# A change to a kernel

A Trainium2 kernel in raw Bass. Each change is traced through the code before it is run; then its result is given, and at the end why.

## The inputs

From the reference program:

~~~python
D_MODEL = 1024
BATCH = 1
SEQ = 512
DEPTH = 1
CHUNK = 64
N_LEFT_CHUNKS = 8
BAND = (N_LEFT_CHUNKS + 1) * CHUNK
A_HEADS = 8
A_HEAD_DIM = 64
A_WIDTH = A_HEADS * A_HEAD_DIM
REL_CLIP = 256
B_HEADS = 8
B_HEAD_DIM = 64
B_WIDTH = B_HEADS * B_HEAD_DIM
IDX_HEADS = 8
IDX_DIM = 32
TOPK_MAX = 256
Q_BLOCK = 128
ROPE_THETA = 500000.0
ROT_DIM_B = B_HEAD_DIM // 4
ROT_DIM_IDX = IDX_DIM // 4
EPS = 1e-6
NEG = -1e30
SPLIT_SIZES = (
    A_WIDTH, A_WIDTH, A_WIDTH, A_WIDTH,
    B_WIDTH, B_HEAD_DIM, B_HEAD_DIM, B_WIDTH,
    IDX_HEADS * IDX_DIM, IDX_DIM, IDX_HEADS,
    D_MODEL, D_MODEL,
)
IN_WIDTH = sum(SPLIT_SIZES)
DEPTH_2 = 2
N_MIXERS = 2
N_A_LAYERS = (DEPTH_2 + 1) // 2
N_B_LAYERS = DEPTH_2 // 2
HG_HEADS = 6
HG_KDIM = 128
HG_VDIM = 128
HG_CHUNK = 64
HG_F = HG_HEADS * HG_KDIM
HG_V = HG_HEADS * HG_VDIM
MLA_HEADS = 6
MLA_Q_LORA = 384
MLA_KV_LORA = 256
MLA_NOPE = 128
MLA_ROPE = 64
MLA_QK = MLA_NOPE + MLA_ROPE
MLA_VDIM = 128
ROPE_THETA_2 = 10000.0
MIX_W = 768
def setup_inputs(seed=0):
    out = dict(first_inputs(seed))
    for name, value in second_inputs(seed + 1).items():
        if name != "x":
            out[name + "_2"] = value
    return out
def setup_inputs(seed=0):
    import zlib
    import numpy as np
    out = dict(_drawn_inputs(seed))
    spreads = {}
    factors = {'norm_gain': 3.452,
     'b_merge': 8.0,
     'rel_bias': 5.569,
     'mix_norm_g_2': 3.402,
     'ffn_norm_g_2': 2.84,
     'mem_norm_g_2': 8.0,
     'mem_q_norm_g_2': 8.0,
     'mem_k_norm_g_2': 8.0,
     'conv_b_2': 2.913,
     'hg_lb_logits_2': 2.902,
     'hg_out_norm_g_2': 4.622,
     'mla_qa_norm_g_2': 8.0,
     'mla_kva_norm_g_2': 8.0,
     'mla_q_norm_g_2': 8.0,
     'mla_k_norm_g_2': 8.0}
    for name, (base, spread) in spreads.items():
        noise = np.random.default_rng([zlib.crc32(name.encode()), seed]).standard_normal(out[name].shape)
        drawn = base * np.exp(spread * noise) if base else spread * noise
        out[name] = __import__('jax').numpy.asarray(drawn.astype(out[name].dtype))
    for name, factor in factors.items():
        out[name] = (out[name] * factor).astype(out[name].dtype)
    return out
~~~

## The kernel

This version passes the check below. Parts that the changes do not touch are left out, as marked.

~~~python
import itertools
from contextlib import ExitStack
import numpy as np
import concourse.bass as bass
from concourse import mybir
F32 = mybir.dt.float32
F32R = mybir.dt.float32r
I32 = mybir.dt.int32
I8 = mybir.dt.int8
ALU = mybir.AluOpType
ACT = mybir.ActivationFunctionType
P = 128
TOK = 512
NT = TOK // P
D = 1024
KD = D // P
# ... lines 17 to 22 left out
DH = 64
NHEAD = 8
# ... lines 25 to 31 left out
RING = 4
SPLIT = 2
# ... lines 34 to 46 left out
        self.slabs, self.banks, self.kts, self.empties = slabs, banks, kts, empties
        self.done = slabs[-1] + 1
# ... lines 49 to 51 left out
    jobs, emptied, place, before, n, u, at_ = {}, [], [], [], 0, 0, 0
# ... lines 53 to 135 left out
JOBS, EMPTIED, PLACE, BEFORE, NSLAB = plan_stream()
NSLAB += SPLIT
HALVED = [1] + list(range(JOBS["mk01"].slabs[0], JOBS["qm00"].slabs[0] + 1)) + [JOBS["wo02"].slabs[0]]
# ... lines 139 to 157 left out
HEADS, GROUPS = plan_heads()
def spread_of(name):
    return HEADS[name][0] - 2 * (name[:2] in ("ho", "kn"))
def rooted(q):
    return q - (q > 5)
SCALED = [f"{g}{k}" for g in ("ga", "gb", "za", "zb") for k in range(KD if g[0] == "z" else 4)]
# ... lines 164 to 169 stand in the diff
WO0 = [6, 7, 0, 1, 2, 3, 4, 5]
_t1 = 6.28125
_t2 = float(np.round((2 * np.pi - _t1) * 2 ** 20) / 2 ** 20)
TURN = (_t1, _t2, float(2 * np.pi - _t1 - _t2))
HALFTURN = 3.1415925
ROUND = 12582912.0
def build(nc, stream, xt_in, memt_in, pars, convp, consts, rope_tabs, toep, masks8, resets, cz_in, pos_in, out):
    with ExitStack() as ctx:
        BASE = 16512
        KB = 1024
        def at(name, shape, kb, dt=F32):
            return nc.alloc_sbuf_tensor_at(name, shape, dt, offset=BASE + int(kb * KB))
        def bank(name):
            return ctx.enter_context(nc.psum_tensor(name, [P, TOK], F32))
        def sem(name):
            return ctx.enter_context(nc.semaphore(name))
# ... lines 186 to 188 left out
        RAW = at("RAW", [P, RING, SLAB], 48)
        WH = at("WH", [P, SPLIT, SLAB], 64, F32R)
        WL = at("WL", [P, SPLIT, SLAB], 72, F32R)
# ... lines 192 to 202 left out
        TMP = at("TMP", [P, 2, TOK], 110)
# ... lines 204 to 208 left out
        A0 = 115
        QA = at("QA", [P, 4, TOK], A0 + 0)
        KA = at("KA", [P, 4, TOK], A0 + 8)
        VA = at("VA", [P, NT, 512], A0 + 16)
        QB = at("QB", [P, 4, TOK], A0 + 24)
# ... lines 214 to 220 left out
        KBT = at("KBT", [P, TOK], A0 + 58)
        COSB = at("COSB", [P, TOK], A0 + 60)
        SINB = at("SINB", [P, TOK], A0 + 62)
        PT2 = at("PT2", [P, 2, TOK], A0 + 60)
        VB = at("VB", [P, NT, DH], A0 + 64)
# ... lines 226 to 233 stand in the diff
        YAL = at("YAL", [P, 4, TOK], A0 + 8, F32R)
        YBL = at("YBL", [P, 4, TOK], A0 + 16, F32R)
        YBH = at("YBH", [P, 4, TOK], A0 + 24, F32R)
        MH = at("MH", [P, KD, TOK], A0 + 32, F32R)
        ML = at("ML", [P, KD, TOK], A0 + 48, F32R)
# ... lines 239 to 246 left out
        YH = at("YH", [P, KD, TOK], A0 + 0, F32R)
        YL = at("YL", [P, KD, TOK], A0 + 16, F32R)
        HB = at("HB", [P, HG, TOK], A0 + 0)
# ... lines 250 to 291 left out
        YLM = at("YLM", [P, 2, TOK], A0 + 68, F32R)
# ... lines 293 to 295 left out
        HALF = [slice(0, DH), slice(DH, P)]
# ... lines 297 to 300 left out
        SC = [bank(f"SC{i}") for i in range(2)]
        TB = bank("TB")
        OB = bank("OB")
        DB = [DBS[:, i, :] for i in range(4)] + [TB[:, :]]
        RB = [TB, OB]
        RH = [RS, SB[:, 1, :]]
# ... lines 307 to 311 left out
        def square_at(idx):
            if idx < KN0:
                return SQ[:, idx % 2, :]
            return (SQ[:, 0, :], SQ[:, 1, :], PB[:, 0, :], PB[:, 1, :])[(idx - KN0) % 4]
        GAIN2 = LBC[:, 8:16]
        GAINQK = LBC[:, 1:2]
# ... lines 318 to 323 stand in the diff
            c = COLS[name][0] + i
            return PAR[:, c:c + 1]
        raw_in = [sem(f"raw_in{i}") for i in range(RING)]
        hi_done = sem("hi_done")
        lo_done = sem("lo_done")
        hi_half = sem("hi_half")
# ... lines 330 to 332 left out
        dve_emptied = sem("dve_emptied")
# ... lines 334 to 365 left out
        qn_sum = sem("qn_sum")
        vb_turned = sem("vb_turned")
        acc_done = sem("acc_done")
        xh_done = sem("xh_done")
        xl_done = sem("xl_done")
        kb_high = sem("kb_high")
# ... lines 372 to 377 stand in the diff
        sum_made = sem("sum_made")
        x_back = sem("x_back")
        squared = sem("squared")
        scaled = sem("scaled")
        rot_done = sem("rot_done")
        turn_clear = sem("turn_clear")
        qb_turned = sem("qb_turned")
        roped = sem("roped")
# ... lines 386 to 456 left out
        def flipped(s):
            if s["kind"] == "m0":
                return TB[:, :].rearrange("p (e w) -> p e w", e=2), PT[:, 0, :].rearrange("p (e w) -> p e w", e=2)
            pt = (PT2 if s["kind"] in "ab" else PT3) if s["g"] // 2 % 2 else PT
            return DBS[:, 0:2, 0:s["w"]], pt[:, :, 0:s["w"]]
        def steps_a():
            for p in range(4):
                for i in range(NT):
                    for e in range(2):
# ... lines 466 to 472 stand in the diff
                                   kind="a", grp=p)
        def steps_b():
            for p in range(4):
                for i in range(NT):
                    for e in range(2):
                        r, h = slice(DH * e, DH * e + DH), 2 * p + e
                        w = P * (i + 1)
                        off = {1: 0, 2: 256, 3: 640}.get(i, 0)
                        q = QS[:, h, P * i:P * i + P]
                        yield dict(qk=[(q, KBH[:, 0:w]), (q, KBL[:, 0:w])], w=w,
                                   bias=CHB if i == 0 else MB[:, off:off + w],
                                   v=[VB[:, s, :] for s in range(i + 1)],
                                   bank=OUT2[p % 2], o=OUT2[p % 2][r, P * i:P * i + P], first=(i == 0 and e == 0), last=(i == NT - 1 and e == 1),
                                   kind="b", grp=p)
        def steps_m(l):
            for p in range(2):
                for i in range(NT):
                    for e in range(2):
                        r = slice(DH * e, DH * e + DH)
# ... lines 492 to 494 left out
                        qk = [(stack[:, P * i:P * i + P], k[:, h, :]) for k in k_parts]
                        yield dict(rq=RQM[:, c:c + 1], both=RQM[:, c - e:c - e + 2], qk=qk, w=MEM,
                                   bias=CZ[:, 0:MEM],
                                   v=[MVT[l][:, s, DH * h:DH * h + DH] for s in range(2)],
                                   bank=MOUT[l][p], o=MOUT[l][p][r, P * i:P * i + P], first=(i == 0 and e == 0), last=(i == NT - 1 and e == 1),
                                   kind=f"m{l}", grp=p)
        def steps_l():
            for j in range(0, MLH, 2):
                for i in range(NT):
                    for e in range(2):
# ... lines 505 to 507 left out
                        yield dict(rq=HR[:, GROUPS["qn"][0] % 2, c, :],
# ... lines 509 to 514 left out
                                   kind="l", grp=h)
# ... lines 516 to 524 left out
        for name, it in (("ab", list(steps_a()) + list(steps_b())), ("m0", list(steps_m(0))),
                         ("lm", list(steps_lm()))):
# ... lines 527 to 544 left out
        def _(sp):
# ... lines 546 to 551 left out
            for j in range(2, RING):
                sp.dma_start(RAW[:, j, :], stream[j]).then_inc(raw_in[j], 16)
            for i, t in enumerate((COSI, SINI, COSB, SINB)):
# ... lines 555 to 557 left out
            with sp.Fori(1, NSLAB // RING) as it:
                for j in range(RING):
                    sp.wait_ge(lo_done, it * RING + (j - RING + 1))
                    sp.dma_start(RAW[:, j, :], stream[bass.ds(it * RING + j, 1)].rearrange("o p n -> (o p) n")
                                 ).then_inc(raw_in[j], 16)
            for n in range(NSLAB // RING * RING, NSLAB):
                sp.wait_ge(lo_done, n - RING + 1)
                sp.dma_start(RAW[:, n % RING, :], stream[n]).then_inc(raw_in[n % RING], 16)
            for m in range(KD):
                sp.wait_ge(dve_emptied, EMPTIED[JOBS[f"dn1{m}"].banks[0]][1])
                sp.dma_start(out[m], X[:, m, :]).then_inc(out_done, 16)
            sp.wait_ge(out_done, 16 * KD)
        @block.gpsimd
        def _(pool):
            def low(j, n):
                s = j % SPLIT
                pool.wait_ge(hi_done, n + 1)
                nc.gpsimd.tensor_tensor(WL[:, s, :], RAW[:, j, :], WH[:, s, :].bitcast(F32),
# ... lines 576 to 581 stand in the diff
                    for j in range(RING):
                        low(j, it * RING + j)
                for n in range(b * RING, end):
                    low(n % RING, n)
            def low_in_halves(n):
                a, b = slice(0, SLAB // 2), slice(SLAB // 2, SLAB)
                pool.wait_ge(hi_half, HALVED.index(n) + 1)
                nc.gpsimd.tensor_tensor(WL[:, n % SPLIT, a], RAW[:, n % RING, a], WH[:, n % SPLIT, a].bitcast(F32),
                                        ALU.subtract).then_inc(lo_half, 1)
                pool.wait_ge(hi_done, n + 1)
# ... lines 592 to 601 stand in the diff
            lows(HALVED[-2] + 1, s0 + 1)
            pool.wait_ge(decays_ready, 1)
            pool.wait_ge(exp_done, segments["m0"][-1][1]["g"] + 1)
            for h in range(HG):
                b = HB[:, h, :]
                for l in range(8):
# ... lines 608 to 610 left out
                    elif h:
                        pool.wait_ge(lv_x, 9 * h - 2 * (l == 0))
                    if l < 7:
# ... lines 614 to 617 left out
                        nc.gpsimd.tensor_tensor(ev[:, :, 1, :], bv[:, :, 1, :], ref, ALU.subtract)
                        nc.gpsimd.tensor_tensor(ev[:, :, 0, :], ref, bv[:, :, 0, :], ALU.subtract).then_inc(lv_e, 1)
                    else:
                        bv = b.rearrange("p (n m) -> p n m", m=P)
                        nc.gpsimd.tensor_tensor(e.rearrange("p (n m) -> p n m", m=P),
                                                bv[:, :, P - 1:P].broadcast_to([P, NT, P]), bv, ALU.subtract).then_inc(lv_e, 1)
                    if h and l == 7:
                        low((s0 + h + 1) % RING, s0 + h + 1)
                    if h == 1 and l == 1:
                        pool.wait_ge(lv_w, 10)
                        low((s0 + 1) % RING, s0 + 1)
            n = JOBS["wo02"].slabs[0]
            low((n - 1) % RING, n - 1)
            low_in_halves(n)
            def rope_key_low(h):
                pool.wait_ge(kr_high, h + 1)
                nc.gpsimd.tensor_tensor(KRL[:, h, :], KRD[:, h, :], KRH[:, h, :].bitcast(F32), ALU.subtract).then_inc(kr_low, 1)
            lows(n + 1, JOBS["uqn0"].slabs[0])
# ... lines 636 to 644 left out
        def _(pe):
            mm = nc.tensor.matmul
            def wait_empty(u):
                if BEFORE[u] is not None:
                    who, c = EMPTIED[BEFORE[u]]
                    pe.wait_ge(act_emptied if who == "act" else dve_emptied, c)
# ... lines 651 to 653 left out
            def feature_tiles(name, hi, lo, n=TOK, xready=None, inputs=None):
# ... lines 655 to 658 left out
                for k in range(job.kts):
                    sl = job.slabs[k // 8]
                    s, c = sl % SPLIT, slice(P * (k % 8), P * (k % 8) + P)
                    if sl in HALVED and k % 8 == 0:
                        pe.wait_ge(lo_half, HALVED.index(sl) + 1)
                    elif k % 8 == 0 or sl in HALVED and k % 8 == 4:
                        pe.wait_ge(lo_done, sl + 1)
                    if xready is not None:
                        pe.wait_ge(xl_done, xready + k + 1)
# ... lines 668 to 678 left out
            def packed_tiles(name, operands, part=None):
# ... lines 680 to 683 left out
                for a, (hi, lo) in enumerate(operands):
                    wait_empty(job.banks[a])
# ... lines 686 to 700 left out
            def token_tiles(name, hi, lo, n, tiles=NT, xready=None, part=None):
                job = JOBS[name]
                per = job.kts // len(job.slabs)
                for j, sl in enumerate(job.slabs):
                    s = sl % SPLIT
                    for kk in range(per):
                        k = j * per + kk
                        if sl in HALVED and kk == 0:
                            pe.wait_ge(lo_half, HALVED.index(sl) + 1)
                        elif kk == (per // 2 if sl in HALVED else 0):
                            pe.wait_ge(lo_done, sl + 1)
                        if xready is not None:
                            pe.wait_ge(xl_done, xready + k + 1)
                        for t in range(tiles):
                            if k == 0:
                                wait_empty(job.banks[t])
# ... lines 717 to 737 left out
            def spread(o, src):
                for t in range(src.shape[-1] // P):
                    last = nc.tensor.transpose(o[:, P * t:P * t + P], src[:, P * t:P * t + P], IDENT)
# ... lines 741 to 753 left out
            def attention(seg, banks_read, beside=None, pieces=lambda k: 2 * (k >= 2), third=(), turned=()):
                n, twos, late = len(seg), seg[0][0]["kind"] == "a", seg[0][0]["kind"] == "m1"
                def values_of(pair):
                    pe.wait_ge(pt_done, pair[0]["g"] // 2 + 1)
                    if pair[0]["first"] and pair[1]["left"]:
                        pe.wait_ge(o_out, pair[1]["left"])
                    nv = len(pair[0]["v"])
                    _, pt = flipped(pair[0])
                    for t in range(nv):
                        for e, s in enumerate(pair):
# ... lines 764 to 767 left out
                for k in range(n + 3 + late):
                    if k < n:
                        pair = seg[k]
                        if pair[0]["scored"] and "rq" in pair[0]:
                            pe.wait_ge(score_read, pair[0]["scored"] - SCALED0)
                        elif pair[0]["scored"]:
# ... lines 774 to 779 stand in the diff
                        if pair[0]["kind"] == "m1":
                            pe.wait_ge(mk_low, 4)
                            pe.wait_ge(qm_low, 4)
                        if pair[0]["kind"] == "l" and pair[0]["first"]:
                            pe.wait_ge(kr_low, pair[1]["grp"] + 1)
                            pe.wait_ge(qr_low, pair[1]["grp"] + 1)
                        parts = range(len(pair[0]["qk"]))
                        for a, s in ([(a, s) for s in pair for a in parts] if pair[0]["kind"] == "m1" else itertools.product(parts, pair)):
                            last = mm(s["score"][:, 0:s["w"]], *s["qk"][a], start=(a == 0), stop=(a == len(s["qk"]) - 1))
                            if a == len(s["qk"]) - 1:
# ... lines 790 to 798 left out
                    if 2 <= k < n + 2:
                        pair = seg[k - 2]
                        if pair[0]["g"]:
                            pe.wait_ge(pt_done, pair[0]["g"] // 2)
                        tb, _ = flipped(pair[0])
                        for wait in turned if k == 2 else ():
                            pe.wait_ge(*wait)
                        for e, s in enumerate(pair):
# ... lines 807 to 810 left out
            def rotate(r, mat, src, ready):
                pe.wait_ge(*ready)
                if r >= 2:
                    pe.wait_ge(roped, r - 1 if r < 8 else r)
                mm(RB[r % 2 if r < 8 else 0][:, :], mat, src, start=True, stop=True).then_inc(rot_done, 1)
# ... lines 816 to 832 left out
            def head_spread(name, bank_=None):
# ... lines 834 to 839 left out
                src = HB[:, int(name[2]), :] if group[:2] == "ho" else RH[q % 2]
                if group == "mk":
                    c = slice(MEM * (q % 2), MEM * (q % 2) + MEM)
                    bank_, src = (SC[1], OB)[q // 2][:, c], RH[q // 2][:, c]
                spread(bank_ if bank_ is not None else (SC[1], OB)[q % 2], src[:, 0:n]).then_inc(hs_rb, 1)
# ... lines 845 to 850 left out
            for k, _ in enumerate(feature_tiles("iq1", xh, xl)):
                if k == 6:
# ... lines 853 to 857 left out
                    last.then_inc(vb_turned, 1)
            norm_spread(0)
            feature_job("ikb", xh, xl)
            pe.wait_ge(vb_turned, 2)
# ... lines 862 to 869 left out
            pe.wait_ge(roped, 4)
# ... lines 871 to 885 left out
            pe.wait_ge(*emptied("ka3", dve_emptied))
            pe.wait_ge(*emptied("va"))
# ... lines 888 to 985 left out
            first, second = (feature_tiles(f"wo0{k}", lambda j: YH[:, WO0[j], :],
# ... lines 987 to 1145 left out
            pe.wait_ge(roped, 12)
# ... lines 1147 to 1160 left out
        def _(act):
            A = nc.scalar.activation
            split_next = [0]
            def high(n, turn=0, turns=0):
                if n >= SPLIT:
                    act.wait_ge(slab_used, turn * turns + (n - SPLIT + 1))
                act.wait_ge(raw_in[n % RING], turn * (16 * turns // RING) + 16 * (n // RING + 1))
                if n in HALVED:
                    A(WH[:, n % SPLIT, 0:SLAB // 2], RAW[:, n % RING, 0:SLAB // 2], ACT.Copy).then_inc(hi_half, 1)
                    A(WH[:, n % SPLIT, SLAB // 2:], RAW[:, n % RING, SLAB // 2:], ACT.Copy).then_inc(hi_done, 1)
                else:
                    A(WH[:, n % SPLIT, :], RAW[:, n % RING, :], ACT.Copy).then_inc(hi_done, 1)
# ... lines 1173 to 1180 left out
            def job_ready(name):
                split_past(name)
                act.wait_ge(slab_used, JOBS[name].done)
# ... lines 1184 to 1186 left out
            def norm_squares(ni, src, ready, n=TOK, tiles=range(KD)):
                for k in tiles:
# ... lines 1189 to 1191 left out
                    A(SQ[:, k % 2, 0:n] if k else PB[:, 0, 0:n], src(k), ACT.Square).then_inc(sq_done, 1)
# ... lines 1193 to 1201 left out
            def late_tile(k, dk, b, gain, final=None):
# ... lines 1203 to 1209 left out
                A(flat(X[:, dk, :]), DB[b][:, :], ACT.Copy).then_inc(x_back, 1)
            def head_square(idx, src, n=TOK):
# ... lines 1212 to 1217 left out
                A(square_at(idx)[:, 0:n], src, ACT.Square).then_inc(hs_sq, 1)
# ... lines 1219 to 1227 left out
            def attention(seg, after=None, ending=None, outputs=False):
                n = len(seg)
                def high_out(pair):
                    for s in pair:
                        if s["last"]:
                            act.wait_ge(pv_done, s["g"] // 2 + 1)
                            A(YH1[:, s["grp"] + 6 * (s["kind"] == "m1"), :], s["bank"][:, :], ACT.Copy).then_inc(o_high, 1)
                for k in range(n + 1):
# ... lines 1236 to 1247 left out
                    if k >= 1:
# ... lines 1249 to 1254 left out
                        A(pt, tb, ACT.Copy).then_inc(pt_done, 1)
# ... lines 1256 to 1279 left out
            A(SQ[0:72, 1, :], DB[JOBS["vbiw"].bank()][0:72, :], ACT.Copy).then_inc(act_emptied, 1)
# ... lines 1281 to 1284 left out
            act.wait_ge(vb_turned, 1)
# ... lines 1286 to 1290 left out
            last.then_inc(vb_turned, 1)
# ... lines 1292 to 1294 left out
            for a in range(P // IDXD):
                A(IK[IDXD * a:IDXD * a + IDXD, :], both[DH:DH + IDXD, :], ACT.Copy)
            for half in HALF:
                last = A(KBT[half, :], both[0:DH, :], ACT.Copy)
# ... lines 1299 to 1302 left out
            for i in range(1, NT):
                w = P * (i + 1)
                for h in range(IDXH):
# ... lines 1306 to 1309 left out
                    n += 1
                    if n in (4, 8):
                        split_past(f"qa{n // 4 + 1}")
                    elif n % 4 == 0:
                        split_past(f"ka{n // 4 - 3}")
            act.wait_ge(roped, 4)
# ... lines 1316 to 1324 stand in the diff
                else:
                    split_past("va")
# ... lines 1327 to 1332 stand in the diff
                for to, at_ in ((DH * h, DH * h + 8), (DH * h + 8, DH * h)):
                    act.dma_start(QBT[to:to + 8, :, :], QB[at_:at_ + 8, :, :]).then_inc(qb_turned, 16)
            def scaled_evac(name, *args, **kw):
                split_past(name)
                act.wait_ge(xscaled, SCALED.index(name) + 1)
                evac(name, *args, **kw)
            def query_high(p):
                act.wait_ge(roped, 5 + p)
                for e, r in enumerate(HALF):
# ... lines 1342 to 1357 stand in the diff
            scaled_evac("za7", ZA[:, 7, :], ACT.Identity, bias=col("bm0", 7))
            act.wait_ge(act_emptied, EMPTIED[JOBS["za7"].banks[0]][1])
            act.wait_ge(pv_done, segments["ab"][-1][0]["g"] // 2 + 1)
            for a in range(2):
                act.dma_start(MRAW[a][:, :, :], memt_in[:, 4 * a:4 * a + 4, :]).then_inc(mem_in, 16)
# ... lines 1363 to 1392 left out
            def memory_squares(l):
                for k in range(2):
                    act.wait_ge(dve_emptied, EMPTIED[JOBS[f"mk{l}{k}"].banks[0]][1])
# ... lines 1396 to 1410 left out
            act.wait_ge(act_emptied, EMPTIED[JOBS["qm01"].banks[0]][1])
            for k in range(2):
                head_square(HEADS[f"qm0{k}"][1][0], QM[:, k, :])
            for k in range(HG):
# ... lines 1415 to 1422 left out
                if k in (1, 2):
                    A(QMS0[HALF[k - 1], k - 1:4:2, :], QM[HALF[k - 1], :, :], ACT.Copy).then_inc(qm0_high, 1)
                if k in (3, 4):
                    act.wait_ge(hs_done, HEADS["mk01"][0] + 1)
                    for half in (HALF[k - 3], HALF[4 - k]):
                        A(MKH0[half, k - 3:4:2, :], MKT[0][HALF[k - 3], :, :], ACT.Copy).then_inc(mk0_high, 1)
            for k in range(HG):
                if k == 4:
                    split_past("hq0")
                act.wait_ge(act_emptied, EMPTIED[JOBS[f"hf{k}"].banks[0]][1])
# ... lines 1433 to 1441 left out
            def next_slab(s):
# ... lines 1443 to 1447 left out
                if s["g"] % 2 and k == 3:
                    act.wait_ge(slab_used, JOBS["hv0"].done)
# ... lines 1450 to 1458 left out
            act.wait_ge(slab_used, JOBS["hv1"].done)
            values(1, (0, 1))
            act.wait_ge(act_emptied, EMPTIED[JOBS["hv1"].banks[1]][1])
# ... lines 1462 to 1464 left out
            def head_out(h):
                act.wait_ge(ho_mm, h + 1)
                A(HQ[:, h, :], OB[:, :], ACT.Copy).then_inc(ho_out, 1)
# ... lines 1468 to 1470 left out
            def square(use, src):
                if use >= 2:
                    act.wait_ge(hs_ss, HEADS[f"ho{use - 2}"][1][0] + 1)
                A(TMP[:, use % 2, :], src, ACT.Square).then_inc(hs_sq, 1)
            def output_high(h, bank_):
                act.wait_ge(out_made, h + 1)
                A(YH[:, h, :], bank_, ACT.Copy).then_inc(yh_made, 1)
# ... lines 1478 to 1515 left out
            def tail(l, ni):
# ... lines 1517 to 1522 left out
                with act.Fori(0, FF // 2) as it:
                    for jj in range(2):
# ... lines 1525 to 1533 left out
                        act.wait_ge(dve_emptied, it * 4 + (EMPTIED[u0 + 2 * jj][1]))
# ... lines 1535 to 1550 left out
            def evacuated(name, t=0):
                act.wait_ge(act_emptied, EMPTIED[JOBS[name].banks[t]][1])
# ... lines 1553 to 1646 left out
        def _(dve):
# ... lines 1648 to 1665 left out
            def first_scaled(name):
                dve.wait_ge(slab_used, JOBS[name].done)
                b = DB[JOBS[name].bank()]
                V.tensor_tensor(b, b, ROOT0[:, :], ALU.mult).then_inc(xscaled, 1)
            def first_out(name, dst, scale=1.0):
                dve.wait_ge(slab_used, JOBS[name].done)
                V.scalar_tensor_tensor(dst, DB[JOBS[name].bank()], scale, ROOT0[:, :], ALU.mult, ALU.mult).then_inc(dve_emptied, 1)
# ... lines 1673 to 1679 left out
            def rope(r, x, cos, sin, turned, ready):
                dve.wait_ge(*ready)
                if r:
                    dve.wait_ge(roped, r)
                link(V.tensor_tensor(TMP[:, 0, :], turned, sin, ALU.mult))
                link(V.tensor_tensor(x, x, cos, ALU.mult))
                V.tensor_tensor(x, x, TMP[:, 0, :], ALU.add).then_inc(roped, 1)
            def late_low(k, dk, b, gain, sums=((SC[1], SQ),)):
                dve.wait_ge(x_back, k + 1)
                V.scalar_tensor_tensor(flat(XL[:, dk, :]), DB[b], gain, flat(XH[:, dk, :]).bitcast(F32), ALU.mult, ALU.subtract
                                       ).then_inc(dve_emptied, 1)
# ... lines 1691 to 1712 left out
            def group_out(s):
                dve.wait_ge(pv_done, s["g"] // 2 + 1)
                p, src = s["grp"], s["bank"][:, :]
                if s["kind"] in "ab":
# ... lines 1717 to 1719 left out
                    src = TMP[:, 0, :]
# ... lines 1721 to 1723 left out
                else:
                    t = p + 6 * (s["kind"] == "m1")
                    dve.wait_ge(o_high, LATENT_OUT[t] - 10)
                    V.tensor_tensor(YL1[:, t, :], src, YH1[:, t, :].bitcast(F32), ALU.subtract).then_inc(o_out, 1)
# ... lines 1728 to 1730 left out
                low = YLM[:, p, :] if s["kind"] == "m0" else lo[:, t, :]
                V.tensor_tensor(low, src, hi[:, t, :].bitcast(F32), ALU.subtract).then_inc(o_out, 1)
                if src is not s["bank"]:
                    dve.wait_ge(o_out, s["group"] + 1)
            def attention(seg, beside=None, keep=False, between=None):
# ... lines 1736 to 1746 left out
                for k in range(n + 4 + late):
# ... lines 1748 to 1751 left out
                    if k < n:
                        for s in seg[k]:
                            g = s["g"]
                            if s["kind"] == "a" and s["first"]:
                                dve.wait_ge(toep_in[s["grp"] % 2], 16 * (1 + s["grp"] // 2))
                            dve.wait_ge(qk_done, seg[k][1]["g"] + 1 if s["kind"] == "m1" else g + 1)
# ... lines 1758 to 1786 left out
            for k in range(KD):
                dve.wait_ge(x_in[k], 16)
                dve.wait_ge(xh_done, k + 1)
                V.scalar_tensor_tensor(XL[:, k, :], X[:, k, :], col("norm_gain", k), XH[:, k, :].bitcast(F32), ALU.mult,
                                       ALU.subtract).then_inc(xl_done, 1)
# ... lines 1792 to 1802 left out
            V.tensor_tensor(LBC[:, 12:18], lg[2], mx, ALU.subtract).then_inc(lb_e, 1)
# ... lines 1804 to 1827 left out
            first_out("qa1", QA[:, 1, :], DH ** -0.5)
            n, off = 0, 0
            for i in range(1, NT):
                w = P * (i + 1)
                sc = MB[:, off:off + w]
                for h in range(IDXH):
# ... lines 1834 to 1841 left out
                    if n in (4, 8):
                        first_out(f"qa{n // 4 + 1}", QA[:, n // 4 + 1, :], DH ** -0.5)
                    elif n % 4 == 0:
                        first_out(f"ka{n // 4 - 3}", KA[:, n // 4 - 3, :])
                off += w
            dve.wait_ge(iacc_done, n)
            def selection():
                off = 0
                for i in range(1, NT):
# ... lines 1851 to 1853 left out
                    for _ in range(TOPK // 8):
                        link(V.max(MX8[:, :], sc))
                        link(V.match_replace(sc, MX8[:, :], sc, TAKEN))
                        yield
                    link(V.tensor_scalar(sc, sc, 0.5 * (TAKEN + BARRED), NEG, ALU.is_gt, ALU.mult))
                    off += w
            chosen = selection()
            for _ in range(40):
# ... lines 1862 to 1869 stand in the diff
                if k and k % 4 == 0:
                    first_scaled(f"za{k // 4 - 1}")
# ... lines 1872 to 1881 stand in the diff
            for k in range(KD):
                first_scaled(f"zb{k}")
                j = JOBS[f"pab{k}"]
                dve.wait_ge(slab_used, j.done)
                dve.wait_ge(za_gate, k + 1)
                V.tensor_tensor(TMP[:, 0, :], DB[j.bank()][:, :], ZA[:, k, :], ALU.mult).then_inc(dve_emptied, 1)
                dve.wait_ge(act_emptied, EMPTIED[JOBS[f"zb{k}"].banks[0]][1])
                V.tensor_tensor(TMP[:, 1, :], DB[j.bank(1)][:, :], SQ[:, k % 2, :], ALU.mult).then_inc(dve_emptied, 1)
                dve.wait_ge(dve_emptied, EMPTIED[j.banks[1]][1])
# ... lines 1891 to 1898 left out
            for k in range(KD):
                j = JOBS[f"o1_{k}"]
                dve.wait_ge(slab_used, j.done)
                V.tensor_tensor(DB[j.bank()], DB[j.bank()], X[:, k, :], ALU.add).then_inc(sum_made, 1)
                for a in range(3 * k, min(3 * k + 3, 2 * KD)):
                    l, t = a // KD, a % KD
                    c = slice(MEM * l, MEM * l + MEM)
                    dve.wait_ge(xh_done, XLB[1] + a + 1)
                    V.scalar_tensor_tensor(MXL[:, t, c], memory(t), col(f"mem{l}", t), MXH[:, t, c].bitcast(F32), ALU.mult,
                                           ALU.subtract).then_inc(xl_done, 1)
# ... lines 1909 to 1921 left out
            def memory_keys(l):
                for k in range(2):
                    j = JOBS[f"mk{l}{k}"]
                    dve.wait_ge(slab_used, j.done)
                    V.tensor_tensor(MKT[l][:, k, :], DB[j.bank()][:, 0:MEM], ROOTM[:, :], ALU.mult).then_inc(dve_emptied, 1)
# ... lines 1927 to 1935 left out
            for src, dst in ((24, RS), (20, TMP[:, 0, :])):
                V.tensor_copy(dst[:, 0:TOK].rearrange("p (t n) -> p t n", n=P),
                              ST[:, src:src + 4].rearrange("p (t o) -> p t o", o=1).broadcast_to([P, NT, P])).then_inc(rs_ready, 1)
# ... lines 1939 to 1948 left out
            def root_scaled(name):
                dve.wait_ge(slab_used, JOBS[name].done)
# ... lines 1951 to 1977 left out
            for e, r in enumerate(HALF):
                dve.wait_ge(qm0_high, e + 1)
                for p in range(2):
                    V.tensor_tensor(QMS0[HALF[1 - e], 2 * p + e, :], QM[r, p, :], QMS0[r, 2 * p + e, :].bitcast(F32),
                                    ALU.subtract).then_inc(qm0_low, 1)
            root_scaled("hf5")
            for e, r in enumerate(HALF):
                dve.wait_ge(mk0_high, 2 * e + 2)
                for half in HALF:
                    V.tensor_tensor(MKL0[half, e:4:2, :], MKT[0][r, :, :], MKH0[r, e:4:2, :].bitcast(F32),
                                    ALU.subtract).then_inc(mk0_low, 1)
# ... lines 1989 to 2003 left out
            def gate(h):
                dve.wait_ge(hg_tanh, h + 1)
                V.scalar_tensor_tensor(HGT[:, h, :], HGT[:, h, :], 1.0, DB[JOBS[f"hg{h}"].bank()], ALU.add, ALU.mult
                                       ).then_inc(dve_emptied, 1)
            def output_made(h, bank_):
                dve.wait_ge(hs_rb, spread_of(f"ho{h}") + 1)
                link(V.scalar_tensor_tensor(bank_, HQ[:, h, :], LBC[:, 0:1], bank_, ALU.mult, ALU.mult))
                dve.wait_ge(dve_emptied, EMPTIED[JOBS[f"hg{h}"].banks[0]][1])
                V.tensor_tensor(bank_, bank_, HGT[:, h, :], ALU.mult).then_inc(out_made, 1)
            def output_gated(h):
                dve.wait_ge(hs_sq, HEADS[f"ho{h}"][1][0] + 1)
                dve.wait_ge(dve_emptied, EMPTIED[JOBS[f"hg{h}"].banks[0]][1])
                link(V.scalar_tensor_tensor(HQ[:, h, :], HQ[:, h, :], LBC[:, 0:1], HGT[:, h, :], ALU.mult, ALU.mult))
            def output_low(h, bank_):
                dve.wait_ge(yh_made, h + 1)
                V.tensor_tensor(YL[:, YLSLOT[h], :], bank_, YH[:, h, :].bitcast(F32), ALU.subtract).then_inc(hs_done, 1)
# ... lines 2020 to 2119 left out
            def tail(l, ni, gain):
# ... lines 2121 to 2135 left out
                with dve.Fori(0, FF // 2) as it:
                    for jj in range(2):
                        pair = it * 2 + (base + jj)
# ... lines 2139 to 2249 left out
            def keys(*heads):
# ... lines 2251 to 2279 left out
def host_layout(inputs):
# ... lines 2281 to 2284 left out
    qa, ka, va, ga, qb, kb, vb, gb, iq, ik, iw, za, zb = (w_in[:, o[i]:o[i + 1]] for i in range(13))
# ... lines 2286 to 2296 left out
    def token(name, w):
        t, slabs = tiles(w), JOBS[name].slabs
# ... lines 2299 to 2411 left out
    return dict(stream=stream, xt=xt, memt=memt, pars=pars, convp=convp, consts=consts, rope=rope_tabs,
                toep=toep, masks8=masks8, resets=resets, cz=cz, pos=f["positions_2"][0].astype(np.int32))
# ... lines 2414 to 2427 left out
~~~

## The check

Each version is built for the chip and then run in the instruction-level simulator with its race detector on. The run must end, and the outputs must be finite and agree with the reference within bounds. A version can fail by a data race, a semaphore race, a deadlock, NaN or inf, wrong values, a read of memory that it has not written, or a refusal by the build. The simulator fills memory that was never written with NaN and refuses most reads of bytes that still belong to an earlier tile.

## Change 1, to the kernel above

~~~diff
--- before.py
+++ after.py
@@ -164,6 +164,7 @@
 SPREAD_AT = [(4, 4), (5, 4), (5, 6)]
 GATE_AT = {0: [1, 2, 4, 5, 7, 7], 5: [0, 1, 1, 2, 2, 3, 4, 5]}
 CROSSED = {(0, 1): 0, (1, 2): 1, (2, 3): 2, (0, 2): 3, (1, 3): 4, (0, 3): 5}
+KEY_ORDER = [0, 2, 1, 3]
 YLSLOT = [0, 6, 2, 3, 4, 5]
 LATENT_OUT = [11, 12, 14, 15, 16, 17, 13, 18]
 WO1 = [0, 1, 6, 2, 3, 4, 5, 7]
@@ -226,8 +227,11 @@
         IW = at("IW", [P, NT, IDXH], A0 + 65)
         MB = at("MB", [P, 1152], A0 + 66)
         ZA = at("ZA", [P, KD, TOK], A0 + 71)
-        QBT = at("QBT", [P, 4, TOK], A0 + 71)
+        QBT = at("QBT", [P, 4, TOK], 100)
         QS = at("QS", [P, NHEAD, TOK], 0, F32R)
+        QAL = at("QAL", [P, 4, TOK], A0 + 0, F32R)
+        KAS = at("KAS", [P, NHEAD, TOK], A0 + 0, F32R)
+        KAL = at("KAL", [P, NHEAD, TOK], A0 + 71, F32R)
         KBH = at("KBH", [P, TOK], A0 + 56, F32R)
         KBL = at("KBL", [P, TOK], A0 + 90, F32R)
         YAH = at("YAH", [P, 4, TOK], A0 + 0, F32R)
@@ -318,6 +322,10 @@
         GAINM = [LBC[:, 2 + l:3 + l] for l in range(2)]
         def memory(k):
             return MRAW[k // 4][:, k % 4, :]
+        def key_high(p, e):
+            return KAS[:, 2 * KEY_ORDER.index(p) + e, :]
+        def key_low(p, e):
+            return KAL[:, 2 * p + e, :]
         def flat(t):
             return t if len(t.shape) == 2 else t.rearrange("p o n -> p (o n)")
         def col(name, i=0):
@@ -372,6 +380,13 @@
         kb_low = sem("kb_low")
         qs_high = sem("qs_high")
         qs_low = sem("qs_low")
+        qa_high = sem("qa_high")
+        qa_low = sem("qa_low")
+        qa_in = sem("qa_in")
+        ka_high = sem("ka_high")
+        ka_in = sem("ka_in")
+        ka_low = sem("ka_low")
+        ka_moved = sem("ka_moved")
         x_again = sem("x_again")
         rscaled = sem("rscaled")
         root_sq = sem("root_sq")
@@ -466,7 +481,8 @@
                         r = slice(DH * e, DH * e + DH)
                         w = P * (i + 1)
                         h = 2 * p + e
-                        yield dict(qk=[(QA[r, p, P * i:P * i + P], KA[r, p, 0:w])], w=w,
+                        q = QS[:, h, P * i:P * i + P]
+                        yield dict(qk=[(q, key_high(p, e)[:, 0:w]), (q, key_low(p, e)[:, 0:w])], w=w,
                                    bias=TP[:, p % 2, e, TOK - w:TOK],
                                    v=[VA[:, s, DH * h:DH * h + DH] for s in range(i + 1)],
                                    bank=OUT2[p % 2], o=OUT2[p % 2][r, P * i:P * i + P], first=(i == 0 and e == 0), last=(i == NT - 1 and e == 1),
@@ -576,6 +592,10 @@
                                         ALU.subtract).then_inc(lo_done, 1)
             def lows(first, end):
                 a, b = -(-first // RING), end // RING
+                if b <= a:
+                    for n in range(first, end):
+                        low(n % RING, n)
+                    return
                 for n in range(first, a * RING):
                     low(n % RING, n)
                 with pool.Fori(a, b) as it:
@@ -592,10 +612,33 @@
                 nc.gpsimd.tensor_tensor(WL[:, n % SPLIT, b], RAW[:, n % RING, b], WH[:, n % SPLIT, b].bitcast(F32),
                                         ALU.subtract).then_inc(lo_done, 1)
             s0 = JOBS["hg0"].slabs[0]
-            nc.gpsimd.memset(QBT[:, :, :], 0.0).then_inc(turn_clear, 1)
             low(0, 0)
             low_in_halves(1)
-            lows(2, JOBS["za7"].done + SPLIT)
+            def query_rest(p):
+                pool.wait_ge(qa_high, p + 1)
+                nc.gpsimd.tensor_tensor(QAL[:, p, :], QA[:, p, :], QS[:, 2 * p, :].bitcast(F32),
+                                        ALU.subtract).then_inc(qa_low, 1)
+            def key_rest(p):
+                pool.wait_ge(ka_high, KEY_ORDER.index(p) + 1)
+                nc.gpsimd.tensor_tensor(key_low(p, 0), KA[:, p, :], key_high(p, 0).bitcast(F32),
+                                        ALU.subtract).then_inc(ka_low, 1)
+            n = JOBS["va"].slabs[0] + 1
+            lows(2, n)
+            for p in range(4):
+                low((n + p) % RING, n + p)
+                query_rest(p)
+            pool.wait_ge(vb_turned, 1)
+            pool.wait_ge(roped, 4)
+            nc.gpsimd.memset(QBT[:, :, :], 0.0).then_inc(turn_clear, 1)
+            m = JOBS["ga0"].slabs[0] + 1
+            lows(n + 4, m)
+            for p in KEY_ORDER[:2]:
+                key_rest(p)
+            for p in KEY_ORDER[2:]:
+                low(m % RING, m)
+                m += 1
+                key_rest(p)
+            lows(m, JOBS["za7"].done + SPLIT)
             lows(JOBS["za7"].done + SPLIT, HALVED[1])
             for n in HALVED[1:-1]:
                 low_in_halves(n)
@@ -774,6 +817,9 @@
                             pe.wait_ge(bm_done, pair[0]["scored"])
                         for wait in third if k == 2 else ():
                             pe.wait_ge(*wait)
+                        if pair[0]["kind"] == "a" and k == 0:
+                            pe.wait_ge(qa_in, 48)
+                            pe.wait_ge(ka_in, 32)
                         if pair[0]["kind"] == "b" and pair[0]["first"]:
                             pe.wait_ge(kb_low, 1)
                             pe.wait_ge(qs_low, 2 * pair[0]["grp"] + 2)
@@ -1316,9 +1362,28 @@
             for p in range(2):
                 act.dma_start(TP[:, p, :, :], toep[p]).then_inc(toep_in[p], 16)
             A(KBH[:, :], KBT[:, :], ACT.Copy).then_inc(kb_high, 1)
+            def first_query_high(p):
+                act.wait_ge(dve_emptied, EMPTIED[JOBS[f"qa{p}"].banks[0]][1])
+                A(QS[:, 2 * p, :], QA[:, p, :], ACT.Copy).then_inc(qa_high, 1)
+            def first_key_high(p):
+                act.wait_ge(dve_emptied, EMPTIED[JOBS[f"ka{p}"].banks[0]][1])
+                A(key_high(p, 0), KA[:, p, :], ACT.Copy).then_inc(ka_high, 1)
+            def rows_to(out, src, done):
+                act.dma_start(out.bitcast(F32), src.bitcast(F32)).then_inc(done, 16)
+            low_half, high_half = HALF
+            even, odd = slice(0, NHEAD, 2), slice(1, NHEAD, 2)
+            act.wait_ge(xl_done, KD)
+            first_query_high(0)
+            first_query_high(1)
             while split_next[0] < JOBS["va"].done + SPLIT - 1:
                 high(split_next[0])
                 split_next[0] += 1
+                if split_next[0] == JOBS["va"].done - 1:
+                    first_query_high(2)
+                    first_query_high(3)
+                elif split_next[0] == JOBS["va"].done:
+                    act.wait_ge(qa_high, 4)
+                    rows_to(QS[high_half, odd, :], QS[high_half, even, :], qa_in)
             for t in range(NT):
                 if t < NT - 1:
                     act.wait_ge(va_part, t + 1)
@@ -1327,6 +1392,15 @@
                 A(VA[:, t, :], DB[JOBS["va"].bank(t)][:, :], ACT.Identity, scale=NR[:, t, :]).then_inc(act_emptied, 1)
             for k in range(4):
                 evac(f"qb{k}", QB[:, k, :], scale=DH ** -0.5)
+                if k == 0:
+                    act.wait_ge(qa_low, 4)
+                    act.wait_ge(qa_in, 16)
+                    rows_to(QS[low_half, odd, :], QAL[high_half, :, :], qa_in)
+                    rows_to(QS[high_half, even, :], QAL[low_half, :, :], qa_in)
+                if k == 2:
+                    act.wait_ge(qa_in, 48)
+                    for p in KEY_ORDER[:2]:
+                        first_key_high(p)
             act.wait_ge(turn_clear, 1)
             act.wait_ge(act_emptied, EMPTIED[JOBS["qb3"].banks[0]][1])
             for h in range(P // DH):
@@ -1342,16 +1416,27 @@
                     A(QS[r, 2 * p + e, :], QB[r, p, :], ACT.Copy).then_inc(qs_high, 1)
             for k in range(4):
                 scaled_evac(f"ga{k}", GA[:, k, :], ACT.Silu)
-                if k == 3:
-                    query_high(0)
+                if k == 0:
+                    act.wait_ge(ka_low, 2)
+                    for p in KEY_ORDER[2:]:
+                        first_key_high(p)
+                if k >= 2:
+                    keys = (KAS, KAL)[k - 2]
+                    act.wait_ge(ka_low, 4)
+                    rows_to(keys[high_half, odd, :], keys[high_half, even, :], ka_moved)
+                    rows_to(keys[low_half, odd, :], keys[high_half, even, :], ka_moved)
             for k in range(4):
                 scaled_evac(f"gb{k}", GB[:, k, :], ACT.Silu)
-                if k < 3:
-                    query_high(k + 1)
+                if k < 2:
+                    keys = (KAS, KAL)[k]
+                    act.wait_ge(ka_moved, 32 * (k + 1))
+                    rows_to(keys[high_half, even, :], keys[low_half, even, :], ka_in)
             def next_bias(s):
                 done, at_ = divmod(s["g"] // 2 - 5, 4)
                 if s is segments["ab"][s["g"] // 2][0] and at_ == 0 and done >= 0:
                     scaled_evac(f"za{done}", ZA[:, done, :], ACT.Identity, bias=col("bm0", done))
+                if s["kind"] == "a" and s["last"]:
+                    query_high(s["grp"])
                 if s["kind"] == "a" and s["last"] and s["grp"] < 2:
                     act.dma_start(TP[:, s["grp"], :, :], toep[s["grp"] + 2]).then_inc(toep_in[s["grp"]], 16)
             attention(segments["ab"], next_bias)
@@ -1862,8 +1947,8 @@
                 next(chosen)
             for k in range(8):
                 first_scaled(SCALED[k])
-                if 2 <= k < 6:
-                    rope(2 + k, QB[:, k - 2, :], COSB[:, :], SINB[:, :], QBT[:, k - 2, :], (qb_turned, 16 * 4))
+                if 1 <= k < 5:
+                    rope(3 + k, QB[:, k - 1, :], COSB[:, :], SINB[:, :], QBT[:, k - 1, :], (qb_turned, 16 * 4))
                 for _ in range(3 if k < 2 else KD if k == 6 else 0):
                     next(chosen, None)
             def gates_scaled(k):
@@ -1872,10 +1957,11 @@
                 if k == 0:
                     dve.wait_ge(kb_high, 1)
                     V.tensor_tensor(KBL[:, :], KBT[:, :], KBH[:, :].bitcast(F32), ALU.subtract).then_inc(kb_low, 1)
-                if 1 <= k <= NHEAD:
-                    p, e = divmod(k - 1, 2)
-                    dve.wait_ge(qs_high, k)
-                    V.tensor_tensor(QS[HALF[1 - e], k - 1, :], QB[HALF[e], p, :], QS[HALF[e], k - 1, :].bitcast(F32),
+                p, e = k // 4 - 1, k % 4 - 1
+                if 0 <= p < 4 and 0 <= e < 2:
+                    h = 2 * p + e
+                    dve.wait_ge(qs_high, h + 1)
+                    V.tensor_tensor(QS[HALF[1 - e], h, :], QB[HALF[e], p, :], QS[HALF[e], h, :].bitcast(F32),
                                     ALU.subtract).then_inc(qs_low, 1)
             attention(segments["ab"], between=gates_scaled)
             dve.wait_ge(o_out, 8)
~~~

### Trace

1. The diff, in order.
- `KEY_ORDER = [0, 2, 1, 3]` is added.
- `QBT` moves from A0+71 to 100. `QAL` and `KAS` are laid at A0+0, `KAL` at A0+71.
- `key_high` and `key_low` name the key slots. Seven semaphores are added.
- `steps_a` takes `q` from `QS` and two key operands.
- `lows` gets a branch without a loop. Pool gains `query_rest` and `key_rest`, and the QBT memset moves later.
- PE waits `qa_in` 48 and `ka_in` 32.
- ACT copies highs and issues DMAs on `qa_in`, `ka_moved` and `ka_in`. `query_high` moves into `next_bias`.
- DVE ropes QB one `k` earlier and makes the QS lows at other `k`.

2. Space, in KiB. QS is 0..16, QBT 100..108, TMP starts at 110. QAL is 115..123, KAS 115..131 (over QA 115..123 and KA 123..131), KAL 186..202 (over ZA), and KBL starts at 205. Among printed names only the intended overlays collide. The lines placing SQ, PT and COSI are left out, so 100..108 cannot be checked by name.

3. Is QBT's memset ordered after earlier users of that space? Pool reaches it after `query_rest(3)`, hence after `qa_high` 4. ACT issues those copies after its indexer loop, the last two when `split_next` equals va.done-1. With D = va.done, `high(D-2)` waited `slab_used` D-3. A va slab carries 1024 floats per partition, two k-tiles of 512, so va has four slabs, and D-3 means PE used va's first. PE waited in `token_tiles`, by `wait_empty`, for ka3's bank to be emptied before that, which follows DVE's 24th indexer step. With `vb_turned` 1 and `roped` 4 the earlier visible users are done. Names not printed stay open.

4. QS lies over 0..16. `act.wait_ge(xl_done, KD)` means DVE has finished its last printed read of X for XL. The placement of X is left out, and query_high already wrote QS while later projections ran, so QS is not over xh or xl.

5. Query data. `first_query_high(p)` writes QS slot 2p. `query_rest(p)` writes QAL[p] in place over QA[p]. DMA 1 copies the high half of even slots to odd slots after `qa_high` 4 and reads only. DMA 3 overwrites the high half of even slots, after `qa_low` 4 and `qa_in` 16, so Pool's and DMA 1's reads are complete. Only DMA 1 can have raised `qa_in` by then, so 16 is its full count. Head 2p becomes [high; low], head 2p+1 [low; high]. PE waits 48, the whole total, which is exact.

6. Could Pool and ACT block each other there? Pool runs low(D-3), rest 0, low(D-2), rest 1, low(D-1), rest 2, low(D), rest 3. ACT issues highs through D-2, then query highs 2 and 3, then high(D-1), which needs slab D-3 used. That needs only low(D-3). high(D) needs slab D-2 used, served by Pool's second low. Nothing circular arises. ACT's `qa_low` 4 depends on low(D), whose high is already issued.

7. `lows(D+1, m)`, if qb takes the four slabs after va, covers four slabs. A multiple of 4 at D+1 gives one loop trip, any other residue gives b equal to a and the straight branch. Every slab is lowered once, and the last call starts at the incremented m.

8. Key slots. `key_high(0)` is slot 0, p=2 slot 2, p=1 slot 4, p=3 slot 6. KA0..KA3 occupy KAS slots 4..7.
- `qa_in` 48 frees QAL before slots 0 and 2 are written.
- `key_rest` 0 and 2 read KA0 and KA2. ACT then waits `ka_low` 2 before writing slots 4 and 6 over them, reading KA1 (slot 5) and KA3 (slot 7).
- `ka_low` 4 precedes any write of odd slots 5 and 7.
The overlay holds.

9. Key duplication. At ga2 ACT issues two DMAs:
`rows_to(keys[high_half, odd, :], keys[high_half, even, :], ka_moved)`
`rows_to(keys[low_half, odd, :], keys[high_half, even, :], ka_moved)`
for KAS. At ga3 it issues the same two for KAL, again with `ka_moved`. Between them stands only `act.wait_ge(ka_low, 4)`, already met, and the waits of an evacuation, which concern `xscaled` and slabs. No wait on `ka_moved` separates the batches.

10. At gb0 comes `act.wait_ge(ka_moved, 32 * (k + 1))`, value 32, with four DMAs outstanding worth 64. Can the KAL batch supply part of the 32? The Trainium skill's page "DMA: Bandwidth & Descriptors" says completion is not FIFO per issuing engine, and that two DMAs in flight on one semaphore can let a wait for the first pass early. Thus 32 can be, for instance, 16 from a KAL copy and 16 from one KAS copy.

11. Does anything else protect KAS? The guarded action is `rows_to(keys[high_half, even, :], keys[low_half, even, :], ka_in)` with keys = KAS. It overwrites the high half of even slots, exactly the source of both KAS copies. If one is unfinished, this overwrite can already be issued. The intervening ga3 and gb0 evacuations take time but are no completion signal. At gb1 the value is 64, the full count, so only the first wait is ambiguous. The fault stands.

12. ZA over KAL. `next_bias` writes ZA0 at pair 5, when head 0 (pairs 0..3) is scored, ZA1 at 9, ZA2 at 13 (head 2 ended at pair 7), ZA3 at 17, ZA4 at 21. Each slot is dead by then.

13. `query_high(p)` at pair 4p+3 writes QS slots of group p, at the same point where TP is reloaded, and the last scores of that group precede its bias step. DVE waits `qs_high` h+1 at k = 5, 6, 9, 10, 13, 14, 17, 18. PE needs `qs_low` 2 first at pair 16. The order is free of a cycle. Rope numbers 4..7 for k = 1..4 keep the `roped` thresholds 5..8.

14. Weighing. Algebra, overlays and slab order close on printed lines. What remains is `ka_moved`: a wait for 32 that increments of four concurrent DMAs can meet. It is present on every schedule that has no completion order between the batches, and a detector should flag the wait itself. The forecast is a semaphore race, with the residual chance that the detector treats the staggered batches of one queue as ordered.

Verdict before the run: it fails with a semaphore race (chance of passing: 22 in 100).

### Result

The version failed with a semaphore race.

~~~text
SemaphoreRace: Activation (I-7582) waits for semaphore $166 ka_moved >= 32, which can be met by Activation (I-7564) (incremented it to 16), Activation (I-7565) (incremented it to 32) and also by Activation (I-7573) (incremented it to 48), Activation (I-7574) (incremented it to 64): on hardware the wait may pass after either.
~~~

## Trying a fix

Steps 9 to 11 found it. I-7582 is the wait at gb0 for ka_moved >= 32; I-7564 and I-7565 are the KAS copies from ga2, I-7573 and I-7574 the KAL copies from ga3, whose increments can replace theirs.

~~~diff
--- before.py
+++ after.py
@@ -1424,4 +1424,6 @@
                     keys = (KAS, KAL)[k - 2]
                     act.wait_ge(ka_low, 4)
+                    if k == 3:
+                        act.wait_ge(ka_moved, 32)
                     rows_to(keys[high_half, odd, :], keys[high_half, even, :], ka_moved)
                     rows_to(keys[low_half, odd, :], keys[high_half, even, :], ka_moved)
~~~

ACT now issues the KAL copies only after both KAS copies have raised ka_moved to 32, so the later wait for 32 counts known increments and 64 stays the total. The KAS copies wait for nothing later, so no deadlock comes in. A hidden risk is that YAL[0] and YAL[2] lie over KAS slots 4 and 6, whose keys belong to the next group; their safety rests on left-out lines. QBT's new space is also unchecked. Chance of passing: 72 in 100.

The patched version passed the check.

The run confirms that no check of the simulator complains with the wait in place; it was not run on a chip. The patch cures the fault: the `KAL` copies cannot start until both `KAS` copies have raised `ka_moved` to 32. It gives up any overlap of the two batches. A semaphore of its own for the `KAL` copies would also do. The run shows no complaint about `YAL` or `QBT`, whose safety rests on left-out lines.

## Why change 1 failed

The rule is in the Trainium skill's "DMA: Bandwidth & Descriptors": completion is not FIFO per issuing engine, and a shared semaphore can reach a count through a later DMA's increments. When DMA batches share a semaphore, an increment that a wait does not count is safe only when it is ordered after that wait or after the increments counted. Before the change the keys did not need this: `steps_a` read `QA` and `KA` in place, with no key copies.

On a chip the wait could pass while a `KAS` copy is unfinished (not run).

The trace in hindsight. The forecast of a semaphore race was right. Steps 9 and 10 decided it, and step 11 added the overwritten source. The result settles step 14's residual doubt: for this wait the checker does not treat the increments of the staggered batches as ordered. The patched version's pass, with the same placements and slab order, shows that the left-out placements in steps 2 to 4 and the `next_bias` timing in step 13, which rested partly on unseen lines, raised no complaint in the simulator. Step 2 does not name `YAL`, which lies over `KAS` slots 4 to 7; that overlay raised none either. Step 9 also relied on an `evac` body that is left out.

To carry over. When several DMA batches share a semaphore, check at each wait that every increment it does not count is ordered after that wait or after the increments it counts. Otherwise reaching the count does not prove that the first batch has finished.
